# A change to a kernel

A Trainium2 kernel in Tile. Each change is traced through the code before it is run; then its result is given, and at the end why.

## The inputs

From the reference program:

~~~python
D_MODEL = 1024
BATCH = 1
SEQ = 1024
DEPTH = 1
DEC_BATCH = 8
DEC_SEQ = 16
PAST_LEN = 256
CHUNK = 64
SGU_CHUNK = 128
SGU_WIDTH = D_MODEL // 2
SGU_GROUPS = 4
SGU_GROUP_DIM = SGU_WIDTH // SGU_GROUPS
SB_HEADS = 8
SB_HEAD_DIM = 64
SB_WIDTH = SB_HEADS * SB_HEAD_DIM
MIX_WIDTH = SGU_WIDTH + SB_WIDTH
IN_WIDTH = 2 * SGU_WIDTH + 3 * SB_WIDTH
SB_Q_BLOCK = 128
N_MEM = 256
MEM_HEADS = 4
MEM_HEAD_DIM = D_MODEL // MEM_HEADS
D_FF = -(-8 * D_MODEL // (3 * 256)) * 256
EPS = 1e-6
kernel_name = 'hybrid_sgu_stickbreak_stream_step'
_drawn_inputs = setup_inputs
def setup_inputs(seed: int = 0) -> dict:
    key = jax.random.key(seed)
    ks = jax.random.split(key, 32)
    f32 = jnp.float32
    def nrm(k, shape, scale=1.0):
        return jax.random.normal(k, shape, f32) * scale
    def gain(k, shape):
        return 1.0 + 0.05 * jax.random.normal(k, shape, f32)
    L = DEPTH
    return {
        'x_prompt': nrm(ks[0], (BATCH, SEQ, D_MODEL)),
        'x_sample': nrm(ks[1], (DEC_BATCH, DEC_SEQ, D_MODEL)),
        'cache_sb_k': nrm(ks[2], (L, DEC_BATCH, PAST_LEN, SB_HEADS, SB_HEAD_DIM)),
        'cache_sb_v': nrm(ks[3], (L, DEC_BATCH, PAST_LEN, SB_HEADS, SB_HEAD_DIM)),
        'cache_mem_k': nrm(ks[4], (L, DEC_BATCH, N_MEM, MEM_HEADS, MEM_HEAD_DIM)),
        'cache_mem_v': nrm(ks[5], (L, DEC_BATCH, N_MEM, MEM_HEADS, MEM_HEAD_DIM)),
        'mem_prompt': nrm(ks[6], (BATCH, N_MEM, D_MODEL)),
        'ln_mix': gain(ks[7], (L, D_MODEL)),
        'w_in': nrm(ks[8], (L, D_MODEL, IN_WIDTH), D_MODEL ** -0.5),
        'g_sgu_v': gain(ks[9], (L, SGU_GROUPS, SGU_GROUP_DIM)),
        'w_sgu': nrm(ks[10], (L, SGU_GROUPS, SGU_CHUNK, SGU_CHUNK), SGU_CHUNK ** -0.5),
        'b_sgu': 1.0 + 0.01 * jax.random.normal(ks[11], (L, SGU_GROUPS, SGU_CHUNK), f32),
        'g_out_sgu': gain(ks[12], (L, SGU_WIDTH)),
        'g_out_sb': gain(ks[13], (L, SB_WIDTH)),
        'w_out': nrm(ks[14], (L, MIX_WIDTH, D_MODEL), MIX_WIDTH ** -0.5),
        'ln_mem': gain(ks[15], (L, D_MODEL)),
        'w_mq': nrm(ks[16], (L, D_MODEL, D_MODEL), D_MODEL ** -0.5),
        'w_mk': nrm(ks[17], (L, D_MODEL, D_MODEL), D_MODEL ** -0.5),
        'w_mv': nrm(ks[18], (L, D_MODEL, D_MODEL), D_MODEL ** -0.5),
        'w_mo': nrm(ks[19], (L, D_MODEL, D_MODEL), D_MODEL ** -0.5),
        'ln_ffn': gain(ks[20], (L, D_MODEL)),
        'w_ffn_gate': nrm(ks[21], (L, D_MODEL, D_FF), D_MODEL ** -0.5),
        'w_ffn_up': nrm(ks[22], (L, D_MODEL, D_FF), D_MODEL ** -0.5),
        'w_ffn_down': nrm(ks[23], (L, D_FF, D_MODEL), D_FF ** -0.5),
        'ln_final': gain(ks[24], (D_MODEL,)),
    }
def setup_inputs(seed=0):
    import zlib
    import numpy as np
    out = dict(_drawn_inputs(seed))
    spreads = {}
    factors = {'b_sgu': 8.0, 'ln_mem': 8.0}
    for name, (base, spread) in spreads.items():
        noise = np.random.default_rng([zlib.crc32(name.encode()), seed]).standard_normal(out[name].shape)
        drawn = base * np.exp(spread * noise) if base else spread * noise
        out[name] = __import__('jax').numpy.asarray(drawn.astype(out[name].dtype))
    for name, factor in factors.items():
        out[name] = (out[name] * factor).astype(out[name].dtype)
    return out
~~~

## The kernel

This version passes the check below. Parts that the changes do not touch are left out, as marked.

~~~python
import math
from contextlib import ExitStack
from itertools import chain, cycle, zip_longest
import concourse.bass as bass
import concourse.tile as tile
from concourse import bass_utils, mybir
from concourse._compat import with_exitstack
F32 = mybir.dt.float32
F32R = mybir.dt.float32r
AF = mybir.ActivationFunctionType
ALU = mybir.AluOpType
PSUM = bass.MemoryType.PSUM
DRAM = bass.MemoryType.DRAM
P = 128
D = 1024
KC = D // P
NT = 9
TOK = NT * P
NP = 1024
GRP = 384
NG = TOK // GRP
# ... lines 22 to 27 stand in the diff
NC_CONST = 128 + 128 + 128 + 16 + 2 + 8
@with_exitstack
def stream_step(ctx: ExitStack, tc: tile.TileContext, I, O, cst):
    nc = tc.nc
# ... lines 32 to 38 stand in the diff
    cur = {}
    def nm(s):
        uid[0] += 1
        return f"{s}_{uid[0]}"
    def banks(**tags):
        cur.clear()
# ... lines 45 to 51 stand in the diff
    ident = csb[:, 0:128]
    trilT = csb[:, 128:256]
    causal = csb[:, 256:384]
    causal_s = csb[:, 384:400]
    ones = csb[:, 400:402]
    own = csb[:, 402:410]
    mhalf = const.tile([P, 4], F32, name="mhalf")
    nc.gpsimd.memset(mhalf, -0.5)
    zero1 = const.tile([P, 1], F32, name="zero1")
    nc.gpsimd.memset(zero1, 0.0)
    gsb = const.tile([P, 4], F32, name="gsb")
    q_d = dram.tile([4, 2, P, TOK], F32, name="q_d")
    k_d = dram.tile([4, 2, P, TOK], F32, name="k_d")
    v_d = dram.tile([NP, 8, P], F32, name="v_d")
    oT_d = dram.tile([512, TOK], F32, name="oT_d")
    a_d = dram.tile([TOK, 512], F32, name="a_d")
    xa_d = dram.tile([TOK, D], F32, name="xa_d")
# ... lines 69 to 74 stand in the diff
    x_p = I["x_prompt"].rearrange("o t d -> (o t) d")
    x_s = I["x_sample"].rearrange("b q d -> (b q) d")
    y_p = O[0].rearrange("o t d -> (o t) d")
    y_s = O[1].rearrange("b q d -> (b q) d")
    k_p = O[2].rearrange("l b t h d -> (l b t) (h d)")
    v_p = O[3].rearrange("l b t h d -> (l b t) (h d)")
    mk_o = O[4].rearrange("l b t h d -> (l b t) (h d)")
    mv_o = O[5].rearrange("l b t h d -> (l b t) (h d)")
    k_s = O[6].rearrange("l b q h d -> (l b q) (h d)")
    v_s = O[7].rearrange("l b q h d -> (l b q) (h d)")
    sgv_s = O[8].rearrange("l b q g e -> (l b q) (g e)")
    csk = I["cache_sb_k"].rearrange("l b t h d -> (l b) t (h d)")
    csv = I["cache_sb_v"].rearrange("l b t h d -> (l b) t (h d)")
    cmk = I["cache_mem_k"].rearrange("l b t h d -> (l b) t (h d)")
    cmv = I["cache_mem_v"].rearrange("l b t h d -> (l b) t (h d)")
    w_in = I["w_in"].rearrange("l k n -> (l k) n")
    w_out = I["w_out"].rearrange("l k n -> (l k) n")
    w_mq = I["w_mq"].rearrange("l k n -> (l k) n")
    w_mk = I["w_mk"].rearrange("l k n -> (l k) n")
    w_mv = I["w_mv"].rearrange("l k n -> (l k) n")
    w_mo = I["w_mo"].rearrange("l k n -> (l k) n")
    w_g = I["w_ffn_gate"].rearrange("l k n -> (l k) n")
    w_u = I["w_ffn_up"].rearrange("l k n -> (l k) n")
    w_d = I["w_ffn_down"].rearrange("l k n -> (l k) n")
    def split(hi, lo, src, gain=None):
        if gain is not None:
            nc.scalar.activation(hi, src, AF.Copy, scale=gain)
            nc.vector.scalar_tensor_tensor(out=lo, in0=src, scalar=gain, in1=hi.bitcast(F32), op0=ALU.mult, op1=ALU.subtract)
            return
        nc.scalar.copy(hi, src)
        nc.vector.tensor_tensor(out=lo, in0=src, in1=hi.bitcast(F32), op=ALU.subtract)
    def mm3(out, lh, ll, rh, rl, first, last):
        nc.tensor.matmul(out, lhsT=lh, rhs=rh, start=first, stop=False)
        nc.tensor.matmul(out, lhsT=lh, rhs=rl, start=False, stop=False)
        nc.tensor.matmul(out, lhsT=ll, rhs=rh, start=False, stop=last)
    def bcast(pl, src, n, name):
        t = pl.tile([P, n], F32, name=name, bufs=1)
        nc.sync.dma_start(t, src.partition_broadcast(P))
        return t
    def inv_rms(ss, n=1):
        r = sm(n)
        nc.gpsimd.tensor_scalar(out=ss, in0=ss, scalar1=EPS, scalar2=None, op0=ALU.add)
        nc.gpsimd.tensor_tensor(out=r, in0=ss, in1=mhalf[:, :n], op=ALU.pow)
        return r
    def norm(npool, xt, gb, bufs=1):
        xs = npool.tile([P, D], F32, tag="xs", bufs=bufs, name=nm("xs"))
        ss = sm()
        nc.scalar.activation(xs, xt, AF.Square, scale=1.0 / 32, accum_out=ss)
        r = inv_rms(ss)
        nc.vector.scalar_tensor_tensor(out=xs, in0=xt, scalar=r, in1=gb, op0=ALU.mult, op1=ALU.mult)
        return xs
    def turn(xs, hT, i):
        g, c = divmod(i, 3)
        for half in range(2):
            tr = ps("tr", [P, 4, P])
            for j in range(4):
                kc = half * 4 + j
                nc.tensor.transpose(tr[:, j, :], xs[:, kc * P:(kc + 1) * P], ident)
            ks = slice(half * 4, half * 4 + 4)
            split(hT[g][0][:, ks, c * P:(c + 1) * P], hT[g][1][:, ks, c * P:(c + 1) * P], tr)
    def norm_T(npool, xt, gb, hT, i):
        turn(norm(npool, xt, gb), hT, i)
    def alloc_hT(pl, name):
        return [(pl.tile([P, KC, GRP], F32R, name=f"{name}h{g}"), pl.tile([P, KC, GRP], F32R, name=f"{name}l{g}"))
                for g in range(NG)]
    rawp = pool(ctx, "raw", bufs=3)
    wr = pool(ctx, "wr", bufs=4)
    def wtile(pl, src, shape):
        raw = rawp.tile(shape, F32, tag="raw", name=nm("raw"))
        nc.sync.dma_start(raw, src)
        h = pl.tile(shape, F32R, tag="w", name=nm("wh"))
        l = pl.tile(shape, F32R, tag="w", name=nm("wl"))
        split(h, l, raw)
        return h, l
    def wcols(pl, w, c0):
        return wtile(pl, w[:, c0:c0 + P].rearrange("(k p) n -> p k n", p=P), [P, KC, P])
    stB = ctx.enter_context(ExitStack())
    bhp = pool(stB, "b_h", bufs=2, side="right")
    vhls, qls, got = [], [], {}
    def head_in(h):
        e, c2 = h % 2, h // 2
        if e == 0:
            ql = bhp.tile([P, NP], F32R, tag="ql", name=nm("ql"))
            nc.sync.dma_start(ql.bitcast(F32), q_d[c2, 1, :, 0:NP])
            qls.append(ql)
        es = slice(e * 64, e * 64 + 64)
        qhh = bhp.tile([P, NP], F32R, tag="qhh", name=nm("qhh"))
        khl = bhp.tile([P, NP], F32R, tag="khl", name=nm("khl"))
        for n in range(2):
            half = slice(n * 64, n * 64 + 64)
            nc.sync.dma_start(khl[half].bitcast(F32), k_d[c2, n ^ e, es, 0:NP])
            nc.sync.dma_start(qhh[half].bitcast(F32), q_d[c2, 0, es, 0:NP])
        if e == 0:
            vhl = bhp.tile([P, 8, 2, P], F32R, tag="vhl", name=nm("vhl"))
            nc.sync.dma_start(vhl.bitcast(F32), v_d[:, h:h + 2, :].rearrange("(n p) e d -> p n e d", p=P))
            vhls.append(vhl)
        got[h] = qhh, qls[-1], khl, vhls[-1]
    with ExitStack() as st:
        banks(acc=(1, 2), tr=(3, 4), z=(5, 6))
        hp = pool(st, "a_h")
        hT = alloc_hT(hp, "ha")
        w2 = pool(st, "a_w", bufs=6)
        sp = pool(st, "a_sgu")
        bt = sp.tile([P, 2, 4], F32, name="bt")
        wsT = sp.tile([P, 2, 4, P], F32, name="wsT")
        stA = ExitStack()
        npool = pool(stA, "a_n", bufs=2)
        ap = pool(stA, "a_s", bufs=2)
        wcount = [0]
        def wgroup(w, c0):
            got = []
            for k in range(4):
                pl = wr if wcount[0] % 5 < 2 else w2
                wcount[0] += 1
                got.append(wtile(pl, w[k * 256:(k + 1) * 256, c0:c0 + 512].rearrange("(j p) n -> p j n", p=P), [P, 2, 512]))
            return got
        def tok_mm(i, wg):
            g, c = divmod(i, 3)
            acc = ps("acc", [P, 512])
            for kc in range(KC):
                wh, wl = wg[kc // 2]
                mm3(acc, hT[g][0][:, kc, c * P:(c + 1) * P], hT[g][1][:, kc, c * P:(c + 1) * P],
                    wh[:, kc % 2, :], wl[:, kc % 2, :], kc == 0, kc == KC - 1)
            return acc
        def x_in(i):
            xt = npool.tile([P, D], F32, tag="xt", name=nm("xt"))
            nc.sync.dma_start(xt, rows(x_p, x_s, i))
            return xt
        cold = npool.tile([P, D], F32, tag="xs", bufs=2, name="cold")
        nc.vector.memset(cold[:, 0:512], 0.0)
        for n in range(4):
            nc.tensor.matmul(ps("acc", [P, 512]), lhsT=cold[:, 0:P], rhs=cold[:, 0:512], start=True, stop=True)
        xt = x_in(0)
        gmix = bcast(npool, I["ln_mix"].rearrange("l d -> (l d)"), D, "gmix")
        nc.sync.dma_start(csb, cst)
        xs = norm(npool, xt, gmix, 2)
        turn(xs, hT, 0)
        wg = wgroup(w_in, 1536)
        xs = norm(npool, x_in(1), gmix, 2)
        turn(xs, hT, 1)
        for i in range(NT):
            if i + 2 < NT:
                xs = norm(npool, x_in(i + 2), gmix, 2)
            acc = tok_mm(i, wg)
            if i + 2 < NT:
                turn(xs, hT, i + 2)
            ko = ap.tile([P, 512], F32, tag="ko", name=nm("ko"))
            nc.scalar.copy(ko, acc)
            nc.scalar.dma_start(rows(k_p, k_s, i), ko)
            tr = ps("tr", [P, 4, P])
# ... lines 225 to 230 left out
        wg = wgroup(w_in, 2048)
        for i in range(NT):
            acc = tok_mm(i, wg)
# ... lines 234 to 236 left out
            if i < 8:
                vt = rawp.tile([P, 8, 2, 64], F32R, tag="raw", name=nm("vt"))
                split(vt[:, :, 0], vt[:, :, 1], acc.rearrange("p (h d) -> p h d", h=8))
                nc.gpsimd.dma_start(v_d[i * P:(i + 1) * P], vt.rearrange("p h n d -> p h (n d)").bitcast(F32))
        for c in range(4):
            wh, wl = wcols(w2 if c in (0, 3) else wr, w_in, 1024 + c * P)
            for g in range(NG):
                acc = ps("acc", [P, GRP])
# ... lines 245 to 251 left out
        wg = wgroup(w_in, 512)
        ap = pool(st, "a_g", bufs=2)
        nc.sync.dma_start(gsb, I["g_out_sb"].rearrange("l (c p) -> p (l c)", p=P))
        gv = bcast(sp, I["g_sgu_v"].rearrange("l g e -> (l g e)"), 512, "gv")
# ... lines 256 to 258 left out
        wsr = rawp.tile([P, 2, 4, P], F32, tag="raw", name="wsr")
# ... lines 260 to 267 left out
            tr = ps("tr", [P, 4, P])
# ... lines 269 to 273 left out
        def sgu_v(i):
            acc = tok_mm(i, wg)
# ... lines 276 to 280 left out
            ss = sm(4)
# ... lines 282 to 300 left out
        wg = wgroup(w_in, 0)
        for i in range(NT):
            acc = tok_mm(i, wg)
# ... lines 304 to 311 left out
            ss = sm()
# ... lines 313 to 319 left out
    with ExitStack() as st:
        banks(acc=(1, 2), z=(5, 6, 7), tr=(3, 4), av=(0,), first=(0, 7))
        mp = pool(st, "bm_c", bufs=2)
        kp = pool(st, "bs_k")
        cp = pool(st, "bs_c")
        sp = pool(st, "b_s", bufs=4)
        w2 = pool(st, "bm_w", bufs=4)
# ... lines 327 to 337 left out
        def sticks(w, zmm, right=None):
# ... lines 339 to 358 left out
        def pair(h, c, got):
            sh = {}
            spans = [(512, 2 * c), (0, 2 * c)] if c >= 2 else [(0, 2 * c)]
            for part, (s, _) in enumerate(spans):
                for qb in (2 * c, 2 * c + 1):
                    e = (qb + 1) * P if part == 0 else 512
                    yield chunk(h, c, qb, s, e, part, len(spans) - 1, sh, got)
        def chunk(h, c, qb, s, e, part, last, sh, got):
# ... lines 367 to 385 left out
            tr = ps("tr", [P, 4, P])
# ... lines 387 to 395 left out
            for j in range(n):
                lo = P if part == 0 and j == n - 1 else 0
# ... lines 398 to 411 left out
        def streams_in():
            for t, src in ((qsr, q_d), (ksr, k_d)):
                lo = tp.tile([P, 4, 256], F32R, tag="ath", name=nm("lo"))[:, :, 0:P].bitcast(F32)
# ... lines 415 to 436 left out
                tr = ps("tr", [P, 4, P])
# ... lines 438 to 454 left out
            tr = ps("tr", [P, 2, P])
            for n in range(2):
                tp_(tr[:, n, :], a[:, n * P:(n + 1) * P], ident)
            at = kp.tile([P, 2, P], F32, tag="at", name=nm("at"))
# ... lines 459 to 461 left out
            av = ps("tr", [P, 4, 32])
# ... lines 463 to 474 left out
            tr = ps("tr", [P, P])
# ... lines 476 to 483 left out
                av = ps("tr", [P, B, 2, Q])
# ... lines 485 to 493 left out
        def mem_load(j):
            raw = rawp.tile([P, 2, 512], F32, tag="raw", name=nm("raw"))
            if j < 16:
                w, _, half = sets[j // 4]
# ... lines 498 to 503 left out
        def mem_split(j, raw, pend):
            pl = cwp if j >= 20 else wr if j % 2 else w2
            hl = [pl.tile([P, 2, 512], F32R, tag="w", name=nm("mw")) for _ in range(2)]
# ... lines 507 to 510 left out
        raws, ws, pend, held = {}, {}, [], []
        def memory():
            for half in range(2):
                for n in range(2):
                    tr = ps("first", [P, 4, P])
                    for j in range(4):
                        kc = half * 4 + j
                        tp_(tr[:, j, :], mrs[n][:, kc * P:(kc + 1) * P], ident)
                    ks = slice(half * 4, half * 4 + 4)
                    hi, lo = mTh[:, ks, n * P:(n + 1) * P], mTl[:, ks, n * P:(n + 1) * P]
# ... lines 521 to 533 left out
            for j in range(16):
                if j % 4 == 0:
                    accs = [ps("acc", [P, 512]) for _ in range(2)]
# ... lines 537 to 539 left out
                for n in range(2):
# ... lines 541 to 544 left out
                    for i in range(2):
                        kc = 2 * k + i
# ... lines 547 to 552 left out
                if k == 3:
                    _, dst, half = sets[j // 4]
# ... lines 555 to 559 left out
        def merge_a():
            xs = mp.tile([P, 2, D], F32, tag="mt", name="xs2")
            aT = mp.tile([P, 2, 2, 4, P], F32R, tag="mt", name="aT2")
            def load(i):
                ar = mp.tile([P, 512], F32, tag="mo", name=nm("ar"))
                nc.sync.dma_start(ar, a_d[i * P:(i + 1) * P, :])
                xt = xs[:, i % 2]
                nc.sync.dma_start(xt, rows(x_p, x_s, i))
                return i, ar, xt
            def prep(i, ar, xt):
                tr = ps("tr", [P, 4, P])
                for c in range(4):
                    tp_(tr[:, c, :], ar[:, c * P:(c + 1) * P], ident)
                ah, al = aT[:, i % 2, 0], aT[:, i % 2, 1]
                split(ah, al, tr)
                return xt, ah, al
            ins = [load(0), load(1)]
# ... lines 577 to 584 left out
            for i in range(NT):
                xt, ah, al = cur
# ... lines 587 to 590 left out
                for half in range(2):
                    pa = ps("acc", [P, 512])
# ... lines 593 to 604 left out
                    hs = slice(half * 512, (half + 1) * 512)
# ... lines 606 to 638 left out
            mr = rawp.tile([P, D], F32, tag="raw", name=f"mr{n}")
            nc.sync.dma_start(mr, mem[n * P:(n + 1) * P, :])
            mrs.append(mr)
        raws[0] = mem_load(0)
# ... lines 643 to 658 left out
        for _ in fill:
# ... lines 660 to 662 left out
    with stD:
        stH = ExitStack()
        hp = pool(stH, "d_h", side="right")
        hT = alloc_hT(hp, "hd")
        with ExitStack() as st:
            banks(acc=(5, 6), tr=(3, 7))
            npool = pool(st, "c_n", bufs=3)
            cp = pool(st, "c_s", bufs=2)
            gmem = bcast(npool, I["ln_mem"].rearrange("l d -> (l d)"), D, "gmem")
            def merge_load(i):
                xt = npool.tile([P, D], F32, tag="xt", name=nm("xt"))
                nc.sync.dma_start(xt, xa_d[i * P:(i + 1) * P, :])
                return xt
            def merge_in(i, xt):
                orr = cp.tile([P, 4, P], F32, tag="or", name=nm("or"))
                nc.sync.dma_start(orr, oT_d[:, i * P:(i + 1) * P].rearrange("(c p) t -> p c t", p=P))
                oh = cp.tile([P, 4, P], F32R, tag="oh", name=nm("oh"))
                ol = cp.tile([P, 4, P], F32R, tag="ol", name=nm("ol"))
# ... lines 681 to 685 left out
                sp_ = ps("tr", [P, 2])
                nc.tensor.matmul(sp_, lhsT=sq1, rhs=ones, start=True, stop=True)
                ss = sm()
                nc.vector.tensor_copy(ss, sp_[:, 0:1])
                return i, xt, oh, ol, inv_rms(ss)
            def merge(i, xt, oh, ol, rb):
                for half in range(2):
                    hs = slice(half * 512, (half + 1) * 512)
                    pb = ps("acc", [P, 512])
# ... lines 695 to 700 left out
            wo = [ws[20 + c] for c in range(4)]
            ins = [merge_in(0, loaded[0])]
# ... lines 703 to 712 left out
        banks(acc=(1, 4), z=(2,), tr=(0, 7), pv=(5,), ss=(3,), ov=(6,))
        stL = ctx.enter_context(ExitStack())
        qp = pool(stL, "d_q", bufs=4)
        kp = pool(stL, "d_k")
        ap = pool(stL, "d_a", bufs=2)
        zp = pool(stL, "e_z")
        sk = pool(stL, "e_k", bufs=2)
# ... lines 720 to 725 left out
        def queries(h):
            got = []
            for dc in range(2):
                wh, wl = wcols(wr, w_mq, (2 * h + dc) * P)
                qr = qp.tile([P, TOK], F32, tag="qr", name=nm("qr"))
                for g in range(NG):
                    acc = ps("acc", [P, GRP])
                    for kc in range(KC):
                        mm3(acc, wh[:, kc, :], wl[:, kc, :], hT[g][0][:, kc, :], hT[g][1][:, kc, :], kc == 0, kc == KC - 1)
                    nc.scalar.activation(qr[:, g * GRP:(g + 1) * GRP], acc, AF.Copy, scale=0.0625)
                got.append(qr)
            return got
        def split_blocks(t, j, src):
            v = t[:, j].rearrange("p g (b w) -> p g b w", w=W)
            split(v[:, :, :, 0:Q], v[:, :, :, 64:64 + Q], src.rearrange("p (g b q) -> p g b q", g=2, b=4))
        def flat(t):
            return t.rearrange("p n k -> p (n k)")
        def keys(pl, kr):
            tr = ps("tr", [P, 2, 2, P])
            for dc in range(2):
                for n in range(2):
                    nc.tensor.transpose(tr[:, dc, n, :], kr[:, n, dc * P:(dc + 1) * P], ident)
            kth = pl.tile([P, 2, 2, P], F32R, tag="kth", name=nm("kth"))
            ktl = pl.tile([P, 2, 2, P], F32R, tag="ktl", name=nm("ktl"))
            split(kth, ktl, tr)
            return kth, ktl
        def values(pl, vr):
            vh = pl.tile([P, 2, 256], F32R, tag="vh", name=nm("vh"))
            vl = pl.tile([P, 2, 256], F32R, tag="vl", name=nm("vl"))
            split(vh, vl, vr)
            return vh, vl
        def pairs(src, cs):
            for b in range(0, B, 2):
                r = sk.tile([P, 2, 2, 256], F32, tag="raw", name=nm("raw"))
                nc.sync.dma_start(r, src[b:b + 2, :, cs].rearrange("b (n p) d -> p b n d", p=P))
                yield b, r[:, 0]
                yield b + 1, r[:, 1]
        def softmax(pl, s_, np_):
            r = slice(0, np_)
            nmx, tot, rc = sm(2), sm(2), sm(2)
            nc.vector.tensor_reduce(out=nmx[r], in_=s_[r], axis=mybir.AxisListType.X, op=ALU.max, negate=True)
            p = pl.tile([P, 2, 256], F32, tag="p", name=nm("p"))
            for t in range(2):
                nc.scalar.activation(p[r, t], s_[r, t], AF.Exp, bias=nmx[r, t:t + 1], accum_out=tot[r, t:t + 1])
            nc.vector.reciprocal(out=rc[r], in_=tot[r])
            for t in range(2):
                nc.vector.tensor_scalar(out=p[r, t], in0=p[r, t], scalar1=rc[r, t:t + 1], scalar2=None, op0=ALU.mult)
            return p
        def prompt_head(h, qr):
            cs = slice(h * 256, (h + 1) * 256)
            r = rawp.tile([P, 2, 2, 256], F32, tag="raw", name=nm("raw"))
            nc.sync.dma_start(r[:, 0], mk_o[:, cs].rearrange("(n p) d -> p n d", p=P))
            nc.sync.dma_start(r[:, 1], mv_o[:, cs].rearrange("(n p) d -> p n d", p=P))
            kth, ktl = keys(kp, r[:, 0])
            vh, vl = values(kp, r[:, 1])
            for c in range(4):
                qh = ap.tile([P, 2, 256], F32R, tag="qh", name=nm("qh"))
                ql = ap.tile([P, 2, 256], F32R, tag="ql", name=nm("ql"))
                for dc in range(2):
                    split(qh[:, dc], ql[:, dc], qr[dc][:, c * 256:(c + 1) * 256])
                s_ = ps("z", [P, 2, 256])
                for t in range(2):
                    ts_ = slice(t * P, (t + 1) * P)
                    for dc in range(2):
                        mm3(s_[:, t], qh[:, dc, ts_], ql[:, dc, ts_], flat(kth[:, dc]), flat(ktl[:, dc]), dc == 0, dc == 1)
                p = softmax(ap, s_, P)
                tr = ps("tr", [P, 2, 2, P])
                for n in range(2):
                    for t in range(2):
                        nc.tensor.transpose(tr[:, n, t], p[:, t, n * P:(n + 1) * P], ident)
                pth = ap.tile([P, 2, 256], F32R, tag="pth", name=nm("pth"))
                ptl = ap.tile([P, 2, 256], F32R, tag="ptl", name=nm("ptl"))
                split(pth, ptl, tr.rearrange("p n t k -> p n (t k)"))
                ov = ps("pv", [P, 2, 256])
                for dc in range(2):
                    ds_ = slice(dc * P, (dc + 1) * P)
                    for n in range(2):
                        mm3(ov[:, dc, :], vh[:, n, ds_], vl[:, n, ds_], pth[:, n, :], ptl[:, n, :], n == 0, n == 1)
                oe = ap.tile([P, 2, 256], F32, tag="oe", bufs=1, name=nm("oe"))
                nc.scalar.copy(oe, ov)
                nc.scalar.dma_start(omT_d[c][cs, :].rearrange("(c p) t -> p c t", p=P), oe)
                yield
        lo_, hi_ = slice(0, 64), slice(64, 128)
        def fold(src, tag):
            t = sa.tile([P, 2, 256], F32, tag="t", name=nm("t"))
            nc.scalar.copy(t[lo_], src[hi_])
            d = sa.tile([P, 2, 256], F32, tag=tag, name=nm(tag))
            nc.vector.tensor_tensor(out=d[lo_], in0=src[lo_], in1=t[lo_], op=ALU.add)
            return d
        def stream_head(h, qr):
            cs = slice(h * 256, (h + 1) * 256)
            for dc in range(2):
                split_blocks(qm, dc, qr[dc][:, NP:TOK])
            ss = ps("ss", [P, 2, 256])
            for b, kr in pairs(cmk, cs):
                kt = keys(sk, kr)
                g, b4 = divmod(b, 4)
                for dc in range(2):
                    for n in range(2):
                        nc.tensor.matmul(ss[:, g], lhsT=qm[:, dc, g, b4 * P:(b4 + 1) * P], rhs=flat(kt[n][:, dc]),
                                         start=b4 == 0 and dc == 0 and n == 0, stop=b4 == 3 and dc == 1 and n == 1)
                if b % 4 == 3:
                    yield
            p = softmax(sa, fold(ss, "s"), 64)
            tr = ps("tr", [P, 2, P])
            for n in range(2):
                for g in range(2):
                    nc.tensor.transpose(tr[:, n, g * 64:(g + 1) * 64], p[lo_, g, n * P:(n + 1) * P], ident[lo_, lo_])
            for n in range(2):
                split_blocks(pm, n, tr[:, n])
            ov = ps("ov", [P, 2, 256])
            for b, vr in pairs(cmv, cs):
# ... lines 838 to 843 left out
                if b % 4 == 3:
                    yield
            oe = fold(ov, "s")
            tr = ps("tr", [P, 2, P])
            for dc in range(2):
                for g in range(2):
                    nc.tensor.transpose(tr[:, dc, g * 64:(g + 1) * 64], oe[lo_, g, dc * P:(dc + 1) * P], ident[lo_, lo_])
            ot = sa.tile([P, 2, P], F32, tag="ot", name=nm("ot"))
            nc.vector.tensor_copy(ot, tr)
            nc.sync.dma_start(omT_d[4][cs, :].rearrange("(c p) t -> p c t", p=P), ot)
        qr = queries(0)
        stW, wo = ExitStack(), []
        for h in range(4):
            if h == 3:
                stH.close()
                wp = pool(stW, "f_w", bufs=12, side="right")
            for c, _ in enumerate(zip_longest(prompt_head(h, qr), stream_head(h, qr))):
                if h == 3 and c < 3:
                    wo += [wtile(wp, w_mo[k * P:(k + 1) * P, :], [P, D]) for k in (2 * c, 2 * c + 1)]
            if h < 3:
# ... lines 864 to 943 stand in the diff
                hs = slice(half * 512, (half + 1) * 512)
                if half == 0:
                    nc.vector.scalar_tensor_tensor(out=xr[i][:, hs], in0=xr[i][:, hs], scalar=r, in1=gfin[:, hs], op0=ALU.mult, op1=ALU.mult)
                    nc.sync.dma_start(rows(y_p, y_s, i)[:, hs], xr[i][:, hs])
# ... lines 948 to 976 stand in the diff
        "ln_mem", "w_mq", "w_mk", "w_mv", "w_mo", "ln_ffn", "w_ffn_gate", "w_ffn_up", "w_ffn_down", "ln_final"]
_OUTS = [(1, 1024, 1024), (8, 16, 1024), (1, 1, 1024, 8, 64), (1, 1, 1024, 8, 64), (1, 1, 256, 4, 256),
         (1, 1, 256, 4, 256), (1, 8, 16, 8, 64), (1, 8, 16, 8, 64), (1, 8, 16, 4, 128)]
def _constants():
    import numpy as np
    p = np.arange(P)
    c = np.zeros((P, NC_CONST), np.float32)
    c[:, 0:128] = p[:, None] == p[None, :]
    c[:, 128:256] = p[:, None] <= p[None, :]
    c[:, 256:384] = np.where(p[None, :] >= p[:, None], -1e30, 0.0)
    c[:, 384:400] = np.where(np.arange(Q)[None, :] >= (p % Q)[:, None], -1e30, 0.0)
    c[:, 400:402] = 1.0
    c[:, 402:410] = p[:, None] // Q == np.arange(B)[None, :]
    return c
def kernel(**inputs):
    import numpy as np
    import concourse.bacc as bacc
    from concourse.bass_utils import run_bass_kernel_spmd
    nc = bacc.Bacc("TRN2", target_bir_lowering=False, num_devices=1)
    arrays, args = {}, {}
    for name in _INS:
        a = np.ascontiguousarray(inputs[name])
        arrays[f"in_{name}_dram"] = a
        args[name] = nc.dram_tensor(f"in_{name}_dram", a.shape, mybir.dt.from_np(a.dtype), kind="ExternalInput").ap()
    c = _constants()
    arrays["in_constants_dram"] = c
    cst = nc.dram_tensor("in_constants_dram", c.shape, F32, kind="ExternalInput").ap()
    outs = [nc.dram_tensor(f"out_{i}_dram", s, F32, kind="ExternalOutput").ap() for i, s in enumerate(_OUTS)]
# ... lines 1005 to 1008 left out
~~~

## The check

Each version is built for the chip and then run in the instruction-level simulator with its race detector on. The run must end, and the outputs must be finite and agree with the reference within bounds. A version can fail by a data race, a semaphore race, a deadlock, NaN or inf, wrong values, a read of memory that it has not written, or a refusal by the build. The simulator fills memory that was never written with NaN and refuses most reads of bytes that still belong to an earlier tile. Tile gives a tile its slot at its first write; tiles of one tag take their slots in the order in which the code first writes them, while other ready work may be reordered; a deadlock over slots is found when the kernel is built. The race detector takes semaphore waits and drains, with what follows from them, as order. Queue order serves between TensorE's matmuls and transposes, except in the row-tile case below; on another engine it does not order a compute instruction's write after an earlier compute instruction's read, whatever the distance. It also counts as data races, when nothing orders them, two engines on one PSUM bank and 32-partition quadrant, reads included; two matmuls from different row tiles of one tiling mode into one bank and quadrant; and two Pool instructions in which different Q7 cores both read or both write the same 16 partitions, the cores being counted from each operand's start partition. A wait on an engine's compute instruction covers its earlier compute instructions. Most reads of SBUF or PSUM bytes last written under another tensor's name are refused, padding included.

## Change 1, to the kernel above

~~~diff
--- before.py
+++ after.py
@@ -22,6 +22,9 @@
 EPS = 1e-6
 FF = 2816
 NF = FF // P
+HF = NF // 2
+TH = TOK // 2
+TN = TH // 2
 B = 8
 Q = 16
 PAST = 256
@@ -32,7 +35,8 @@
     def pool(stack, name, bufs=1, **kw):
         return stack.enter_context(tc.tile_pool(name=name, bufs=bufs, reuse_waits="tile", **kw))
     const = ctx.enter_context(tc.tile_pool(name="const", bufs=1))
-    psum = ctx.enter_context(tc.tile_pool(name="psum", bufs=1, space=PSUM))
+    stP = ctx.enter_context(ExitStack())
+    psum = [stP.enter_context(tc.tile_pool(name="psum", bufs=1, space=PSUM))]
     small = ctx.enter_context(tc.tile_pool(name="small", bufs=8))
     dram = ctx.enter_context(tc.tile_pool(name="scratch", bufs=1, space=DRAM))
     uid = [0]
@@ -45,7 +49,7 @@
         cur.update({t: cycle(n) for t, n in tags.items()})
     def ps(tag, shape):
         n = next(cur[tag])
-        return psum.tile(shape, F32, tag=f"bank{n}", name=nm(tag))
+        return psum[0].tile(shape, F32, tag=f"bank{n}", name=nm(tag))
     def sm(n=1):
         return small.tile([P, n], F32, tag=f"sm{n}", name=nm("sm"))
     csb = const.tile([P, NC_CONST], F32, name="csb")
@@ -69,6 +73,7 @@
     mix_d = dram.tile([TOK, 512], F32, name="mix_d")
     x1_d = dram.tile([TOK, D], F32, name="x1_d")
     x2_d = dram.tile([TOK, D], F32, name="x2_d")
+    hid_d = dram.tile([NF, P, TOK], F32, name="hid_d")
     omT_d = [dram.tile([D, 256 if c < 4 else P], F32, name=f"omT_d{c}") for c in range(5)]
     def rows(p_ap, s_ap, i):
         return p_ap[i * P:(i + 1) * P, :] if i < 8 else s_ap
@@ -864,80 +869,253 @@
                 qr = queries(h + 1)
         stL.close()
     with ExitStack() as stE:
-        with stW, ExitStack() as st:
-            banks(acc=(1, 4), tr=(2, 5))
-            cp = pool(st, "f_s", bufs=2, side="right")
-            xpool = pool(st, "f_x", bufs=3, side="right")
-            hp = pool(stE, "f_h")
-            hT = alloc_hT(hp, "hf")
-            npool = pool(st, "f_n", side="right")
-            gffn = bcast(npool, I["ln_ffn"].rearrange("l d -> (l d)"), D, "gffn")
-            wo += [wtile(wr, w_mo[k * P:(k + 1) * P, :], [P, D]) for k in (6, 7)]
-            def out_in(i):
-                tsl = slice(i * P, (i + 1) * P)
-                orr = rawp.tile([P, KC, P], F32, tag="raw", name=nm("or"))
-                src = omT_d[i // 2][:, (i % 2) * P:(i % 2 + 1) * P].rearrange("(c p) t -> p c t", p=P)
-                for cs in (slice(0, 6), slice(6, KC)):
-                    nc.sync.dma_start(orr[:, cs], src[:, cs])
-                xt = xpool.tile([P, D], F32, tag="xt", name=nm("xt"))
-                nc.sync.dma_start(xt, x1_d[tsl, :])
-                oh = cp.tile([P, KC, P], F32R, tag="oh", name=nm("oh"))
-                ol = cp.tile([P, KC, P], F32R, tag="ol", name=nm("ol"))
-                for cs in (slice(0, 6), slice(6, KC)):
-                    split(oh[:, cs], ol[:, cs], orr[:, cs])
-                return i, xt, oh, ol
-            def out_mm(i, xt, oh, ol):
-                for half in range(2):
-                    hs = slice(half * 512, (half + 1) * 512)
-                    pa = ps("acc", [P, 512])
-                    for c in range(KC):
-                        mm3(pa, oh[:, c, :], ol[:, c, :], wo[c][0][:, hs], wo[c][1][:, hs], c == 0, c == KC - 1)
-                    nc.vector.tensor_tensor(out=xt[:, hs], in0=pa, in1=xt[:, hs], op=ALU.add)
-                nc.gpsimd.dma_start(x2_d[i * P:(i + 1) * P, :], xt)
-            ins = [out_in(0)]
-            for i in range(NT):
-                if i + 1 < NT:
-                    ins.append(out_in(i + 1))
-                out_mm(*ins[i])
-                if i:
-                    norm_T(npool, ins[i - 1][1], gffn, hT, i - 1)
-            norm_T(npool, ins[-1][1], gffn, hT, NT - 1)
-        banks(acc=(3, 6), z=(0, 7), tr=(2, 5, 1, 4))
-        uw_ = pool(stE, "g_w", bufs=4)
-        fp = pool(stE, "g_f", bufs=2)
-        dp = pool(stE, "g_d", bufs=4)
-        xp = pool(stE, "g_x")
-        gfin = bcast(xp, I["ln_final"], D, "gfin")
+        stP.close()
+        psum[0] = stE.enter_context(tc.tile_pool(name="psum_pairs", bufs=1, space=PSUM))
+        stN, stS, stG = ExitStack(), ExitStack(), ExitStack()
+        slots = pool(stE, "f_h", bufs=10)
+        def slot(shape, name):
+            return slots.tile(shape, F32R, tag="h", name=name)
+        def pair(n):
+            return psum[0].tile([P, 2, 512], F32, tag=f"pair{n}", name=nm("pp"))
+        cp = pool(stS, "f_s", bufs=2, side="right")
+        b11, b21, b22 = ([slot([P, 4, TH], f"{t}{n}") for n in range(2)] for t in ("b11", "b21", "b22"))
+        t1, t2, t3, t4 = (slots.tile([P, 4, TH], F32, tag="h", name=f"t{n}") for n in range(1, 5))
+        xpool = pool(stN, "f_x", bufs=3)
+        npool = pool(stN, "f_n")
+        gffn = bcast(npool, I["ln_ffn"].rearrange("l d -> (l d)"), D, "gffn")
+        wo += [wtile(wr, w_mo[k * P:(k + 1) * P, :], [P, D]) for k in (6, 7)]
+        def out_in(i):
+            tsl = slice(i * P, (i + 1) * P)
+            orr = rawp.tile([P, KC, P], F32, tag="raw", name=nm("or"))
+            src = omT_d[i // 2][:, (i % 2) * P:(i % 2 + 1) * P].rearrange("(c p) t -> p c t", p=P)
+            for cs in (slice(0, 6), slice(6, KC)):
+                nc.sync.dma_start(orr[:, cs], src[:, cs])
+            xt = xpool.tile([P, D], F32, tag="xt", name=nm("xt"))
+            nc.sync.dma_start(xt, x1_d[tsl, :])
+            oh = cp.tile([P, KC, P], F32R, tag="oh", name=nm("oh"))
+            ol = cp.tile([P, KC, P], F32R, tag="ol", name=nm("ol"))
+            for cs in (slice(0, 6), slice(6, KC)):
+                split(oh[:, cs], ol[:, cs], orr[:, cs])
+            return i, xt, oh, ol
+        def out_mm(i, xt, oh, ol):
+            acc = pair(i % 2)
+            for half in range(2):
+                hs = slice(half * 512, (half + 1) * 512)
+                pa = acc[:, half]
+                for c in range(KC):
+                    mm3(pa, oh[:, c, :], ol[:, c, :], wo[c][0][:, hs], wo[c][1][:, hs], c == 0, c == KC - 1)
+                nc.vector.tensor_tensor(out=xt[:, hs], in0=pa, in1=xt[:, hs], op=ALU.add)
+            nc.gpsimd.dma_start(x2_d[i * P:(i + 1) * P, :], xt)
+        def turn_halves(xs, i):
+            n0 = min(max(TH - i * P, 0), P)
+            c0, c1 = slice(i * P, i * P + n0), slice(i * P + n0 - TH, (i + 1) * P - TH)
+            both = pair(2 + i % 2).rearrange("p h (j t) -> p h j t", j=4)
+            sub = ALU.subtract
+            for half in range(2):
+                tr = both[:, half]
+                for j in range(4):
+                    kc = half * 4 + j
+                    nc.tensor.transpose(tr[:, j, :], xs[:, kc * P:(kc + 1) * P], ident)
+                if n0:
+                    hi, lo = (b11, b21)[half]
+                    split(hi[:, :, c0], lo[:, :, c0], tr[:, :, 0:n0])
+                if n0 < P and half == 0:
+                    t = t1[:, :, c1]
+                    nc.vector.tensor_tensor(out=t, in0=tr[:, :, n0:P], in1=b11[0][:, :, c1].bitcast(F32), op=sub)
+                    nc.vector.tensor_tensor(out=t, in0=t, in1=b11[1][:, :, c1].bitcast(F32), op=sub)
+            if n0 < P:
+                new = both[:, 1, :, n0:P]
+                nc.vector.tensor_tensor(out=t2[:, :, c1], in0=new, in1=t1[:, :, c1], op=sub)
+                split(b22[0][:, :, c1], b22[1][:, :, c1], new)
+                for out, b, eng in ((t3, b11, nc.vector), (t4, b21, nc.gpsimd)):
+                    t = out[:, :, c1]
+                    for m in range(2):
+                        x, y = t if m else t2[:, :, c1], b[m][:, :, c1].bitcast(F32)
+                        if out is t3:
+                            eng.tensor_tensor(out=t, in0=x, in1=y, op=sub)
+                        else:
+                            eng.tensor_tensor(out=t, in0=y, in1=x, op=ALU.add if m else sub)
+        ins = [out_in(0)]
+        for i in range(NT):
+            if i + 1 < NT:
+                ins.append(out_in(i + 1))
+            out_mm(*ins[i])
+            if i:
+                turn_halves(norm(npool, ins[i - 1][1], gffn), i - 1)
+        stS.close()
+        stW.close()
+        cp = pool(stG, "g_c", side="right")
+        w2 = pool(stG, "g_w", bufs=1, side="right")
+        sp = pool(stG, "g_s", side="right")
+        vp = [pool(stG, "g_p", side="right")]
+        right = {1: b11, 2: b21, 3: b22}
+        ORDER = (1, 5, 6, 2, 7, 3, 4)
+        EDGE = (1, 2, 3, 5, 6, 7, 4)
+        PAIRS = (1, 0, 3, 2)
+        count = [0, 0]
+        def left(w, f, order):
+            raws = []
+            for g in (f, f + HF):
+                raw = rawp.tile([P, KC, P], F32, tag="raw", name=nm("raw"))
+                nc.sync.dma_start(raw, w[:, g * P:(g + 1) * P].rearrange("(k p) n -> p k n", p=P))
+                raws.append(raw)
+            a11, a12, a21, a22 = (raws[i][:, 4 * j:4 * j + 4] for i in range(2) for j in range(2))
+            s = {}
+            def sum_(n, x, y, op):
+                s[n] = sp.tile([P, 4, P], F32, tag=f"s{n}", name=nm("s"))
+                nc.gpsimd.tensor_tensor(out=s[n], in0=x, in1=y, op=op)
+            for n in order:
+                if n in (3, 5) and not s:
+                    sum_(5, a21, a22, ALU.add)
+                    sum_(6, s[5], a11, ALU.subtract)
+                    sum_(7, a11, a21, ALU.subtract)
+                    sum_(3, a12, s[6], ALU.subtract)
+                src = {1: a11, 2: a12, 4: a22}.get(n, s.get(n))
+                pl = wr if count[0] % 5 else w2
+                count[0] += 1
+                hl = pl.tile([P, 2, 4, P], F32R, tag="w", name=nm("wg"))
+                split(hl[:, 0], hl[:, 1], src)
+                yield n, hl
+        def frames(n):
+            hi = cp.tile([P, 4, TH], F32R, name=f"c{n}h")
+            lo = cp.tile([P, 4, TH], F32R, name="c5l") if n == 5 else slot([P, 4, TH], f"c{n}l")
+            for c in range(4):
+                split(hi[:, c], lo[:, c], {5: t1, 6: t2, 7: t3, 4: t4}[n][:, c])
+            right[n] = hi, lo
+        def bank_pair():
+            n = count[1] % 4
+            count[1] += 1
+            return pair(PAIRS[n])[:, :, 0:TN]
+        units = [(w, f) for f in range(HF) for w in (w_g, w_u)]
+        def order_of(u):
+            return EDGE if u in (0, len(units) - 1) else ORDER
+        def lefts():
+            for u, (w, f) in enumerate(units):
+                for n, hl in left(w, f, order_of(u)):
+                    yield n, hl
+        src = lefts()
+        ready = []
+        LA = 3
+        def vt(tag, bufs=1):
+            return vp[tag != "p1"].tile([P, TH], F32, tag=tag, bufs=bufs, name=nm(tag)).rearrange("p (n t) -> p n t", n=2)
+        gates = []
+        def block(u, c):
+            w, f = units[u]
+            if w is w_g:
+                if not gates:
+                    gates.append(slots.tile([P, 4, TH], F32, tag="h", name=nm("g")))
+                gv = gates[-1][:, c[0] * 2 + c[1]].rearrange("p (n t) -> p n t", n=2)
+                return gv, lambda: nc.scalar.activation(gv, gv, AF.Silu)
+            t = vt("t", 2)
+            def product():
+                g = gates[-1][:, c[0] * 2 + c[1]]
+                gv = g.rearrange("p (n t) -> p n t", n=2)
+                nc.vector.tensor_tensor(out=gv, in0=t, in1=gv, op=ALU.mult)
+                nc.scalar.dma_start(hid_d[f + c[0] * HF, :, c[1] * TH:(c[1] + 1) * TH], g)
+            return t, product
+        def add(out, x, y, eng=nc.vector):
+            eng.tensor_tensor(out=out, in0=x, in1=y, op=ALU.add)
+        def multiply(n):
+            m, hl = ready.pop(0)
+            assert m == n
+            acc = bank_pair()
+            rh, rl = right[n]
+            for c in range(4):
+                for k, (a, b) in enumerate(((0, rh), (0, rl), (1, rh))):
+                    for h in range(2):
+                        nc.tensor.matmul(acc[:, h], lhsT=hl[:, a, c], rhs=b[:, c, h * TN:(h + 1) * TN],
+                                         start=c == 0 and k == 0, stop=c == 3 and k == 2)
+            return acc
+        def refill(n):
+            while len(ready) < n and (nxt := next(src, None)) is not None:
+                ready.append(nxt)
+        def load(f):
+            hr = []
+            for g in range(2):
+                t = xp[0].tile([P, TH], F32, tag="x", name=nm("hr"))
+                nc.sync.dma_start(t, hid_d[f, :, g * TH:(g + 1) * TH])
+                hr.append(t)
+            raw = rawp.tile([P, D], F32, tag="raw", name=nm("raw"))
+            nc.sync.dma_start(raw, w_d[f * P:(f + 1) * P, :])
+            return hr, raw
+        def prep(hr, raw):
+            h = slot([P, 2, TOK], nm("hid"))
+            for g in range(2):
+                gs = slice(g * TH, (g + 1) * TH)
+                split(h[:, 0, gs], h[:, 1, gs], hr[g])
+            w = slot([P, 2, D], nm("wd"))
+            split(w[:, 0], w[:, 1], raw)
+            return h, w
+        order = [f + i * HF for f in range(HF) for i in range(2)]
+        chunks = [order[0:2]] + [order[2 + 4 * c:6 + 4 * c] for c in range(5)]
+        have = []
+        xp = []
+        for u in range(len(units)):
+            part = {}
+            if units[u][0] is w_g:
+                gates.clear()
+            end = u == len(units) - 1
+            for k, n in enumerate(order_of(u)):
+                if u == 0 and k == 0:
+                    refill(3)
+                    part[1] = vt("p1", 2)
+                    nc.scalar.copy(part[1], multiply(1))
+                    part[2] = multiply(2)
+                    turn_halves(norm(npool, ins[-1][1], gffn), NT - 1)
+                    stN.close()
+                    vp.append(pool(stG, "g_v", side="right"))
+                    xp.append(pool(stE, "g_x", bufs=6))
+                    frames(5)
+                    continue
+                if u == 0 and k == 1:
+                    continue
+                refill(4)
+                if u == 0 and n in (3, 5, 6):
+                    frames({3: 6, 5: 7, 6: 4}[n])
+                acc = multiply(n)
+                if n in (1, 5):
+                    part[n] = vt(f"p{n}", 2 if n == 1 else 1)
+                    nc.scalar.copy(part[n], acc)
+                elif n == 2:
+                    part[2] = acc
+                elif n == 6:
+                    part[6] = vt("u")
+                    add(part[6], acc, part[1])
+                elif n == 7:
+                    part[7] = vt("w")
+                    add(part[7], acc, part[6])
+                    out, then = block(u, (1, 1))
+                    add(out, part[7], part[5], nc.gpsimd)
+                    then()
+                elif n == 3:
+                    part[3] = acc
+                elif n == 4:
+                    out, then = block(u, (1, 0))
+                    add(out, acc, part[7])
+                    then()
+                if 2 in part and (6 in part or end):
+                    out, then = block(u, (0, 0))
+                    add(out, part.pop(2), part[1])
+                    then()
+                if 3 in part and 6 in part and (7 in part or end or u == 0):
+                    out, then = block(u, (0, 1))
+                    add(out, part.pop(3), part[5])
+                    add(out, out, part[6], nc.gpsimd)
+                    then()
+                if end and k == 3:
+                    loads = [load(f) for f in chunks[0]]
+                if end and k in (4, 5):
+                    have.append(prep(*loads[k - 4]))
+        stG.close()
+        xpool = pool(stE, "h_x", side="right")
+        jp = pool(stE, "h_j", bufs=2, side="right")
+        gfin = xpool.tile([P, D], F32, name="gfin")
         xr = []
         for i in range(NT):
-            t = xp.tile([P, D], F32, name=f"xr{i}")
-            nc.sync.dma_start(t, x2_d[i * P:(i + 1) * P, :])
+            t = xpool.tile([P, D], F32, name=f"xr{i}")
+            nc.gpsimd.dma_start(t, x2_d[i * P:(i + 1) * P, :])
             xr.append(t)
-        def down(fs, last=False):
-            ws = [wtile(dp, w_d[f * P:(f + 1) * P, :], [P, D]) for f, _ in fs]
-            for i in range(NT):
-                tsl = slice(i * P, (i + 1) * P)
-                for half in range(2):
-                    hs = slice(half * 512, (half + 1) * 512)
-                    pd = ps("tr", [P, 512])
-                    for n, ((f, hid), (dh, dl)) in enumerate(zip(fs, ws)):
-                        mm3(pd, hid[0][:, tsl], hid[1][:, tsl], dh[:, hs], dl[:, hs], n == 0, n == len(fs) - 1)
-                    nc.vector.tensor_tensor(out=xr[i][:, hs], in0=pd, in1=xr[i][:, hs], op=ALU.add)
-                    if last:
-                        if half == 0:
-                            junk = uw_.tile([P, D], F32, tag="w", name=nm("junk"))
-                            ss = sm(2)
-                        nc.scalar.activation(junk[:, hs], xr[i][:, hs], AF.Square, scale=1.0 / 32, accum_out=ss[:, half:half + 1])
-                if last:
-                    if sums:
-                        final(i - 1, *sums.pop())
-                    tot, r = sm(), sm()
-                    nc.gpsimd.tensor_scalar(out=tot, in0=ss[:, 0:1], scalar1=ss[:, 1:2], scalar2=EPS, op0=ALU.add, op1=ALU.add)
-                    nc.gpsimd.tensor_tensor(out=r, in0=tot, in1=mhalf[:, 0:1], op=ALU.pow)
-                    nc.vector.tensor_tensor(out=junk[:, hs], in0=xr[i][:, hs], in1=gfin[:, hs], op=ALU.mult)
-                    sums.append((r, junk))
-                elif i % 3 == 2:
-                    yield
+        nc.gpsimd.dma_start(gfin, I["ln_final"].partition_broadcast(P))
         sums = []
         def final(i, r, xg):
             for half in range(2):
@@ -948,29 +1126,36 @@
                 else:
                     nc.scalar.activation(xr[i][:, hs], xg[:, hs], AF.Copy, scale=r)
                     nc.scalar.dma_start(rows(y_p, y_s, i)[:, hs], xr[i][:, hs])
-        hids = []
-        for f in range(NF):
-            gw = wcols(wr if f else uw_, w_g, f * P)
-            uw = wcols(uw_, w_u, f * P)
-            hid = [fp.tile([P, TOK], F32R, tag=f"hid{n}", name=nm("hid")) for n in range(2)]
-            dn = down([hids.pop()]) if hids and f < NF - 1 else None
-            for g in range(NG):
-                gs = slice(g * GRP, (g + 1) * GRP)
-                pg = ps("acc", [P, GRP])
-                for kc in range(KC):
-                    mm3(pg, gw[0][:, kc, :], gw[1][:, kc, :], hT[g][0][:, kc, :], hT[g][1][:, kc, :], kc == 0, kc == KC - 1)
-                pu = ps("z", [P, GRP])
-                for kc in range(KC):
-                    mm3(pu, uw[0][:, kc, :], uw[1][:, kc, :], hT[g][0][:, kc, :], hT[g][1][:, kc, :], kc == 0, kc == KC - 1)
-                sg = fp.tile([P, GRP], F32, tag="sg", name=nm("sg"))
-                nc.scalar.activation(sg, pg, AF.Silu)
-                nc.vector.tensor_tensor(out=sg, in0=pu, in1=sg, op=ALU.mult)
-                split(hid[0][:, gs], hid[1][:, gs], sg)
-                if dn:
-                    next(dn)
-            hids.append((f, hid))
-        for _ in down(hids, True):
-            pass
+        for c, fs in enumerate(chunks):
+            last = c == len(chunks) - 1
+            todo = [] if last else list(chunks[c + 1])
+            now, have, loads = have, [], []
+            for i in range(NT):
+                tsl = slice(i * P, (i + 1) * P)
+                if todo and i % 2 == 0:
+                    loads.append(load(todo.pop(0)))
+                pp = pair((c * NT + i) % 4)
+                for half in range(2):
+                    hs = slice(half * 512, (half + 1) * 512)
+                    pd = pp[:, half]
+                    for n, (hid, wd) in enumerate(now):
+                        mm3(pd, hid[:, 0, tsl], hid[:, 1, tsl], wd[:, 0, hs], wd[:, 1, hs], n == 0, n == len(now) - 1)
+                    nc.vector.tensor_tensor(out=xr[i][:, hs], in0=pd, in1=xr[i][:, hs], op=ALU.add)
+                    if last:
+                        if half == 0:
+                            junk = jp.tile([P, D], F32, tag="w", name=nm("junk"))
+                            ss = sm(2)
+                        nc.scalar.activation(junk[:, hs], xr[i][:, hs], AF.Square, scale=1.0 / 32, accum_out=ss[:, half:half + 1])
+                if loads and i % 2 == 1:
+                    have.append(prep(*loads.pop(0)))
+                if last:
+                    if sums:
+                        final(i - 1, *sums.pop())
+                    tot, r = sm(), sm()
+                    nc.gpsimd.tensor_scalar(out=tot, in0=ss[:, 0:1], scalar1=ss[:, 1:2], scalar2=EPS, op0=ALU.add, op1=ALU.add)
+                    nc.gpsimd.tensor_tensor(out=r, in0=tot, in1=mhalf[:, 0:1], op=ALU.pow)
+                    nc.vector.tensor_tensor(out=junk[:, hs], in0=xr[i][:, hs], in1=gfin[:, hs], op=ALU.mult)
+                    sums.append((r, junk))
         final(NT - 1, *sums.pop())
 _INS = ["x_prompt", "x_sample", "cache_sb_k", "cache_sb_v", "cache_mem_k", "cache_mem_v", "mem_prompt",
         "ln_mix", "w_in", "g_sgu_v", "w_sgu", "b_sgu", "g_out_sgu", "g_out_sb", "w_out",
~~~

### Trace

1. Hunks in order.
 - Constants: HF=11, TH=576, TN=288.
 - `psum` becomes a one-element list whose pool sits on `stP`; `ps` indexes it.
 - `hid_d` is a new DRAM tile [22,128,1152].
 - Output projection and norm: tag "h" with 10 slots, `pair` PSUM tiles (2 banks, 4 tags), `turn_halves` writing b11, b21, b22, t1 to t4.
 - FFN gate/up: seven products per unit, 22 units, results to `hid_d`.
 - Down projection: six chunks over `hid_d`, xr and junk in right-side pools.

2. Algebra. The A sums are s5=a21+a22, s6=s5-a11, s7=a11-a21, s3=a12-s6. The right frames are t1=b12-b11, t2=b22-t1, t3=t2-b11=b22-b12, and t4=b21-t2, from `y - x` and then `+ b21l`. The outputs are C11=P2+P1, u=P6+P1, w=P7+u, C22=w+P5, C21=P4+w, C12=P3+P5+u. Because t4 has its sign turned, plus P4 is right. This is the Winograd form and it is exact. `EDGE` reaches n=3 first and `ORDER` reaches n=5 first; both trigger the sums while `s` is empty.

3. Column indices of `turn_halves`. i=0: n0=128, c0=0:128. i=4: n0=64, c0=512:576, c1=0:64. i=5: n0=0, c1=64:192. i=8: c1=448:576. For i=8, b11[448:576] came from tiles 3 and 4, already written. The ranges tile 0:576 on both sides.

4. Does `multiply(1)` read an unwritten b11? Tile 4 is turned in the loop at i=5. b11 and b21 end at tile 4, so both are complete. b22 is first read at k=2, after `turn_halves(..., NT - 1)`. Frame 5 is built before k=2, frames 6, 7 and 4 at n=3, 5 and 6. Each precedes its product.

5. Tag "h" in unit 0. Ten tiles fill ten slots. c5 lies wholly in `cp`, so `frames(5)` frees t1; c6l then takes t1's slot, c7l t2's, c4l t3's, and the gate t4's. The gate is first written at the C11 block after n=6, by when `frames(4)` has been issued. t2's other readers (t3, t4) are earlier. A later gate waits for the previous pair's DMA of `hid_d`, also earlier in code. No cycle.

6. PSUM. Four pairs of 4 KiB are 16 KiB. Each product uses two banks, 288 columns each, `start` on the first matmul of each bank. Pair order 1,0,3,2: in unit 0, P1=1, P2=0, P3=3, P5=2, P6=1, P7=0, P4=3. P1 is copied at once; P2 and P3 are consumed after n=6, before P7 and P4 want those pairs. The last unit uses the same order with `end` opening the gate for P3. In middle units P2 and P3 are consumed in their own step. `turn_halves` reads one bank from ScalarE and VectorE; both lie in one tile, and Tile serializes same-bank engine pairs within a tensor.

7. Operand legality. GpSimd touches the raw tiles, t2, t4, b21, the s tiles, w, p5, u and out, and the small norm tiles (ss, tot, r, mhalf): all SBUF. The Trainium skill bars GpSimd from PSUM, and none of these is PSUM. VectorE adds take at most one PSUM input (`acc` with part[1], part[6], part[7] or part[5]). Matmul operands (hl, b, c, hid, wd) are F32R tiles written by `split`; N is 288 or 512.

8. Weight slots. Counts 0,5,10 go to w2 (1 slot), the rest to wr (4), all 4 KiB. `refill(4)` before multiply j emits tiles to j+3, whose slots belonged to tiles at or before j-1, whose matmuls are issued. Raw has 3 slots; each unit needs two, and the earlier unit's splits are issued before the generator resumes. Closes.

9. Down chunks: 2,4,4,4,4,4 rows, sum 22. `hid_d[0]` and `hid_d[11]` were written in unit 1, and tile tracking orders the DMA read. Prep at k=4,5 takes four slots; b11, b21, b22 have six free by then.

10. Do later preps deadlock? In chunk 1 `now` holds 8 slots and the next chunk wants 8. The first prep takes the two left; the second, at i=3, needs a slot whose last matmul is at i=8, later in code. Those matmuls depend on `pp`, xr and tiles already prepared, not on the waiting prep. Other ready work may be reordered past a waiting first write, so the i=4 to 8 matmuls and VectorE adds go ahead. Loads 2 to 4 hold exactly 6 x tiles and 3 raws, so they do not block either. Chunk 0 has the same shape with its fourth prep. It slows the chunk border but is not a cycle.

11. SBUF in bytes at the widest point, after `g_v` and `g_x` open. raw 12288, wr 16384, f_h 92160, g_c 5×9216=46080, g_w 4096, g_s 8192, g_p 4608, g_v 5×2304=11520, g_x 13824: 209152. const is 1664+96=1760 and small 24×32=768, giving 211680 against about 212,800 (about 208 KiB). Slack is about 1,100. The earlier point (f_h, f_x 12288, f_n 8192, f_w 49152, f_s 16384, raw, wr) is 209376. Both fit; any hidden resident pool is not visible, though b_h (40 KiB) could not have been open in the passing version's matching phase either (184 KiB plus 40).

12. Pool order. Right: f_w, then f_s; closed f_s then f_w. Left: f_h, f_x, f_n; `stN` closes before `g_x`. Last in, first out on each side. The name `pair` is rebound after the earlier generators are spent. `load` uses `xp[0]`, filled in unit 0.

13. Tail. junk has 2 slots, and `final(i - 1)` reads the previous junk before a third. xr and gfin come by DMA before use; x2_d is tracked. p1, u, w and t are written over all 576 columns before they are read.

14. Weighing: no fault is found. The riskiest access is the late prep that waits on slots used to i=8; it closes because the matmuls reading `now` need nothing from `have`. What remains is the narrow SBUF slack. A pass is expected.

Verdict before the run: it passes the check (chance of passing: 77 in 100).

### Result

The version passed the check. It also gave the right result on a Trainium2 chip.

## Why change 1 passed

A near version deadlocked:

~~~text
DeadlockException: Deadlock detected!
Tile wg_1944_10099 (needed by I-10100, InstTensorCopy from kernel.py::109) is waiting for a slot of tag 'w' of pool 'g_w' (bufs=1); all of that tag's slots are held by wg_1924_9901.
Tile raw_1957_10223 (needed by I-10224, InstDMACopy from kernel.py::960) is waiting for a slot of tag 'raw' of pool 'raw' (bufs=3); all of that tag's slots are held by raw_1930_9982, raw_1931_9984, raw_1956_10221.
[cut]
~~~

From that version to this one:

~~~diff
--- before.py
+++ after.py
@@ -1094,5 +1094,5 @@
                     add(out, acc, part[7])
                     then()
-                if 2 in part and (6 in part or u == 0 or end):
+                if 2 in part and (6 in part or end):
                     out, then = block(u, (0, 0))
                     add(out, part.pop(2), part[1])
~~~

The tightest place is tag "h" in unit 0. Its `bufs=10` slots hold b11, b21 and b22 (six tiles, read by every later unit) and t1 to t4.

`frames(5)` keeps both halves in `cp`, so t1 becomes free. After that each `lo` half takes the slot of the frame drained before it: c6l takes t1's, c7l t2's, c4l t3's. A `split` cannot free its own source for its own `lo`, so one spare slot must be there each time.

The gate takes its slot at its first write, the `add(out, part.pop(2), part[1])` that follows `block(u, (0, 0))`. With `6 in part or end` in unit 0, that write comes at n=6, after `frames(4)`, and gets t4's slot.

The near version's `u == 0` let it run at n=3, where `frames(6)` had just freed t2. The gate then took t2's slot and c7l was left waiting for t3's, while `frames(7)` still had to read t3 into c7l. Product 7 could not finish.

The printed waits on `g_w` and `raw` are likely consequences: wg_1924_9901 is likely unit 0's operand for product 7, whose slot frees only after that product. The cut message prints no wait on tag "h". That a slot is given at first write, in code order within a tag, is the stated Tile rule; the slot chain comes from the code.

The trace in hindsight. The forecast was right. Step 5 decided it: it gives the chain "c6l then takes t1's slot, c7l t2's, c4l t3's, and the gate t4's", and places the gate's first write after `frames(4)`. Step 14 names the late prep as the riskiest access; the near version broke at the gate, which step 5 had already closed. The build settles the doubts of steps 10 and 11: the waiting prep forms no cycle, and the space fits. Step 11 could not see whether a hidden pool was resident, so it rested partly on left-out lines.

To carry over. When a change hands freed slots of one tag from tile to tile, list who takes each slot at first write, in code order. Check that a condition that moves one first write earlier does not take the slot that a copy needs while its own source is still held.
